# A change to a kernel

A Trainium2 kernel in raw Bass. Each change is traced through the code before it is run; then its result is given, and at the end why.

## The inputs

From the reference program:

~~~python
D_MODEL = 1024
BATCH = 1
SEQ = 512
DEPTH = 1
HG_HEADS = 4
HG_KDIM = 128
HG_VDIM = 128
HG_WIDTH = HG_HEADS * HG_KDIM
HG_CHUNK = 64
ATT_GROUPS = ((128, 1), (512, 4), (2048, 16))
ATT_HEADS_PER_GROUP = 4
ATT_HEAD_DIM = 128
N_ATT_HEADS = ATT_HEADS_PER_GROUP * len(ATT_GROUPS)
ATT_QKV_WIDTH = N_ATT_HEADS * ATT_HEAD_DIM
ATT_WIDTH = ATT_HEADS_PER_GROUP * ATT_HEAD_DIM
ATT_BLOCK = 128
ALIBI_MAX = 8.0
COL_WIDTHS = (HG_WIDTH, HG_WIDTH, HG_HEADS * HG_VDIM, HG_HEADS * HG_VDIM,
              ATT_QKV_WIDTH, ATT_QKV_WIDTH, ATT_QKV_WIDTH, D_MODEL, D_MODEL)
IN_COLS = sum(COL_WIDTHS)
D_FF = 2816
CONV_W = 3
N_MOD = 6
EPS = 1e-6
kernel_name = "hybrid_hgrn2_dilated_attn_convffn_adaln"
_drawn_inputs = setup_inputs
def setup_inputs(seed: int = 0) -> dict:
    key = jax.random.key(seed)
    ks = jax.random.split(key, 18)
    nrm = jax.random.normal
    f32 = jnp.float32
    D = D_MODEL
    return {
        "x": nrm(ks[0], (BATCH, SEQ, D), f32),
        "c": nrm(ks[1], (BATCH, D), f32),
        "w_ada": nrm(ks[2], (DEPTH, D, N_MOD * D), f32) * (0.5 * D ** -0.5),
        "b_ada": nrm(ks[3], (DEPTH, N_MOD * D), f32) * 0.01,
        "g_norm_mix": 1.0 + 0.02 * nrm(ks[4], (DEPTH, D), f32),
        "w_in": nrm(ks[5], (DEPTH, D, IN_COLS), f32) * D ** -0.5,
        "lb_logits": 0.1 * nrm(ks[6], (DEPTH + 1, HG_WIDTH), f32),
        "g_hg_norm": 1.0 + 0.02 * nrm(ks[7], (DEPTH, HG_HEADS, HG_VDIM), f32),
        "w_branch_a": nrm(ks[8], (DEPTH, HG_HEADS * HG_VDIM, D), f32) * (HG_HEADS * HG_VDIM) ** -0.5,
        "w_branch_b": nrm(ks[9], (DEPTH, ATT_WIDTH, D), f32) * ATT_WIDTH ** -0.5,
        "w_out": nrm(ks[10], (DEPTH, D, D), f32) * D ** -0.5,
        "g_norm_ffn": 1.0 + 0.02 * nrm(ks[11], (DEPTH, D), f32),
        "w_up": nrm(ks[12], (DEPTH, D, 2 * D_FF), f32) * D ** -0.5,
        "conv_w": nrm(ks[13], (DEPTH, CONV_W, D_FF), f32) * CONV_W ** -0.5,
        "conv_b": 0.01 * nrm(ks[14], (DEPTH, D_FF), f32),
        "w_down": nrm(ks[15], (DEPTH, D_FF, D), f32) * D_FF ** -0.5,
        "g_final": 1.0 + 0.02 * nrm(ks[16], (D,), f32),
    }
def setup_inputs(seed=0):
    import zlib
    import numpy as np
    out = dict(_drawn_inputs(seed))
    spreads = {}
    factors = {'b_ada': 3.143,
     'g_norm_mix': 4.412,
     'lb_logits': 8.0,
     'g_hg_norm': 7.074,
     'g_norm_ffn': 13.767,
     'conv_b': 39.059,
     'g_final': 8.287}
    for name, (base, spread) in spreads.items():
        noise = np.random.default_rng([zlib.crc32(name.encode()), seed]).standard_normal(out[name].shape)
        drawn = base * np.exp(spread * noise) if base else spread * noise
        out[name] = __import__('jax').numpy.asarray(drawn.astype(out[name].dtype))
    for name, factor in factors.items():
        out[name] = (out[name] * factor).astype(out[name].dtype)
    return out
~~~

## The kernel

This version passes the check below. Parts that the changes do not touch are left out, as marked.

~~~python
from contextlib import ExitStack
import numpy as np
import concourse.bass as bass
from concourse import mybir
F32 = mybir.dt.float32
F32R = mybir.dt.float32r
I8 = mybir.dt.int8
ALU = mybir.AluOpType
ACT = mybir.ActivationFunctionType
AX_X = mybir.AxisListType.X
P = 128
D = 1024
S = 512
KT = D // P
TT = S // P
HEADS = 4
# ... lines 17 to 24 left out
FT = D_FF // P
# ... lines 26 to 34 left out
U_GB = U_GA + 4
U_A = U_GB + 4
U_B = U_A + 2
U_OUT = U_B + 2
# ... lines 39 to 46 left out
SLOT_LEVEL = 6
SLOT_KDT, SLOT_UPD, SLOT_O, SLOT_SS = 12, 13, 15, 16
SLOT_STAT = U_PAIR + 3 * PAIRS + 2
# ... lines 50 to 87 stand in the diff
        if u >= 2:
            for t in range(tiles_of(u)):
                use(("g", u, t), "gemm")
        for name in small_products(u):
            use(name, "small")
    for half in range(2):
        for j in range(KT // 2):
            use(("xT2", half, j), "turn")
# ... lines 96 to 98 left out
        table[name] = (i, base[i])
# ... lines 100 to 103 left out
def tiles_of(u):
    if U_PAIR <= u < U_HG:
        p, what = divmod(u - U_PAIR, 3)
        return 4 if what == 2 and pair(p)[2] == 1 else 2
    if U_HI <= u < U_PAIR or U_A <= u < U_UP:
        return 4
    return 2
# ... lines 111 to 147 left out
BANKS = plan_banks()
# ... lines 149 to 156 left out
def layer_kernel(nc, x, c, w_ada, b_ada, g_norm_mix, w_in, lb_logits, g_hg_norm, w_branch_a, w_branch_b, w_out,
                 g_norm_ffn, w_up, conv_w, conv_b, w_down, g_final, out):
    with ExitStack() as ctx:
        BASE = 16512
        def at(name, kb, shape, dt=F32):
            return nc.alloc_sbuf_tensor_at(name, shape, dt, offset=BASE + int(kb * KB))
        raw = [at(f"w_raw{i}", 120 + 8 * i, [P, 2048]) for i in range(2)]
        whi = [at(f"w_hi{i}", 136 + 8 * i, [P, 2048], F32R) for i in range(2)]
        wlo = [at(f"w_lo{i}", 152 + 8 * i, [P, 2048], F32R) for i in range(2)]
        raw.append(at("w_raw_2", 48, [P, 2048]))
        whi.append(at("w_hi_2", 64, [P, 2048], F32R))
        wlo.append(at("w_lo_2", 72, [P, 2048], F32R))
        h_hi = at("h_hi", 168, [P, KT, S], F32R)
# ... lines 170 to 177 stand in the diff
        hp = at("hp", 16, [P, HEADS, S])
        hv = at("hv", 24, [P, TT, HW])
        dec = at("dec", 32, [P, HEADS, S])
# ... lines 181 to 191 left out
        ya_hi = at("ya_hi", 40, [P, HEADS, S], F32R)
        ya_lo = at("ya_lo", 48, [P, HEADS, S], F32R)
# ... lines 194 to 204 left out
        yb_hi = at("yb_hi", 64, [P, HEADS, S], F32R)
        yb_lo = at("yb_lo", 76, [P, HEADS, S], F32R)
# ... lines 207 to 221 left out
        squares = at("squares", 184, [P, TT, D])
# ... lines 223 to 226 left out
        B_ADA, G_MIX, G_FFN, G_HG, LB, N_VEC = 0, 48, 56, 64, 68, 76
        off = 200.0
        def small(name, cols, rows=P, dt=F32):
# ... lines 230 to 234 left out
        ones = small("ones", P)
# ... lines 236 to 240 left out
        vec_rows = small("vec_rows", P, N_VEC)
        conv_rows = small("conv_rows", P, 88)
        vec = small("vec", N_VEC)
        convc = small("convc", 88)
        mod = small("mod", 48)
        csig = small("csig", 8)
        csilu = small("csilu", 8)
        lbd = small("lbd", 4)
        lb = small("lb", 4)
        oml = small("oml", 4)
        a1 = small("a1", 8)
        a2 = small("a2", 8)
        gp = small("gp", 16)
        ssq = small("ssq", 12)
        ssp = small("ssp", 16)
        mean3 = small("mean3", 4)
        rstd = small("rstd", 12)
# ... lines 258 to 266 left out
        bank = [ctx.enter_context(nc.psum_tensor(f"bank{i}", [P, 512], F32)) for i in range(8)]
        def sem(name):
            return ctx.enter_context(nc.semaphore(name))
        full = [sem(f"bank_full{b}") for b in range(8)]
        free = [sem(f"bank_free{b}") for b in range(8)]
        raw_in = [sem(f"raw_in{i}") for i in range(2)]
        hi_done = sem("hi_done")
        share_in = [sem(f"share_in{j}") for j in range(KT // 2)]
        hi_share, lo_share = sem("hi_share"), sem("lo_share")
        lo_done = sem("lo_done")
        down_used = sem("down_used")
# ... lines 278 to 288 stand in the diff
        masks_done = sem("masks_done")
        consts = sem("consts")
        dchain = sem("dve_chain")
        glast_done = sem("glast_done")
        pchain = sem("pool_chain")
        csig_done, lbd_done = sem("csig_done"), sem("lbd_done")
        lb_done = sem("lb_done")
        sq_done = sem("sq_done")
        rstd_done = sem("rstd_done")
        xn_done = [sem("xn_act"), sem("xn_dve")]
        xn2_done = [sem(f"xn_ffn_tile{t}") for t in range(TT)]
        h2_tmp_done, h2_hi_done = sem("h2_tmp_done"), sem("h2_hi_done")
        h2_lo_done = [[sem(f"h2_lo_{eng}_half{half}") for eng in ("dve", "pool")] for half in range(2)]
# ... lines 302 to 307 stand in the diff
        f_done, logf_done = sem("f_done"), sem("logf_done")
        d1_done, e_done, z_done, p_done = sem("d1_done"), sem("e_done"), sem("z_done"), sem("p_done")
        eg_done, kdif_done, ke_done, kdec_done = sem("eg_done"), sem("kdif_done"), sem("ke_done"), sem("kdec_done")
        odd_done = sem("odd_done")
        osq_done, rs_done, yfull_done, yahi_done, yalo_done = (
            sem("osq_done"), sem("rs_done"), sem("yfull_done"), sem("yahi_done"), sem("yalo_done"))
# ... lines 314 to 316 left out
        ybfull_done, ybhi_done, yblo_done = sem("ybfull_done"), sem("ybhi_done"), sem("yblo_done")
# ... lines 318 to 325 left out
        def claim(eng, name):
            b, n = BANKS[name]
            if n:
                eng.wait_ge(free[b], n)
            return bank[b]
        def filled(ins, name):
            ins.then_inc(full[BANKS[name][0]], 1)
        def ready(eng, name):
            b, n = BANKS[name]
            eng.wait_ge(full[b], n + 1)
            return bank[b]
        def release(ins, name):
            ins.then_inc(free[BANKS[name][0]], 1)
# ... lines 339 to 346 stand in the diff
        def h2_part(half, k):
            return h_tmp2[k // 2 % 2][:, k % 2, HALF[half]]
# ... lines 349 to 354 left out
        def cols_of(w, c0):
            return w[0][:, bass.ds(c0, 256)].rearrange("(k p) c -> p k c", p=P)
        def unit_source(u):
            if u < U_PAIR:
                return cols_of(w_in, 256 * u)
            if u < U_HG:
                p, what = divmod(u - U_PAIR, 3)
                return cols_of(w_in, (C_AQ, C_AK, C_AV)[what] + 256 * p)
            if u < U_GA:
                return cols_of(w_in, C_HG + 256 * (u - U_HG))
            if u < U_A:
                return cols_of(w_in, C_GATES + 256 * (u - U_GA))
            if u < U_OUT:
                w, j = (w_branch_a, u - U_A) if u < U_B else (w_branch_b, u - U_B)
                return w[0][:, 512 * j:512 * j + 512].rearrange("(k p) c -> p k c", p=P)
            return cols_of(w_out, 256 * (u - U_OUT))
        x_tok = x[0].rearrange("(t p) d -> p t d", p=P)
# ... lines 372 to 374 left out
        def _(sp):
            def rows(dst, r0, src, n):
                sp.dma_start(dst[r0:r0 + n, :], src).then_inc(vec_in, 16)
            def load_unit(u, src, slot):
                sp.wait_ge(hi_done, u - 1)
                sp.wait_ge(lo_done, u - 1)
# ... lines 381 to 391 stand in the diff
                    rows(vec_rows, G_HG, g_hg_norm.rearrange("l h p -> (l h) p"), 4)
# ... lines 393 to 407 stand in the diff
                    sp.wait_ge(yblo_done, HEADS)
                    sp.dma_start(x1[:, :, :], x_tok).then_inc(x_again, 16)
# ... lines 410 to 420 stand in the diff
                load_unit(2 * i + U_UP + 1, cols_of(w_up, i * 256 + D_FF), 1)
            def down_rows(i):
                return w_down[0][bass.ds(i * 256, 256), :].rearrange("(k p) c -> p k c", p=P)
            with sp.Fori(0, FT // 4) as i:
# ... lines 425 to 427 left out
            for t in range(TT - 2):
                sp.wait_ge(y_done, t + 1)
                sp.dma_start(out_tok[:, t, :], x1[:, t, :]).then_inc(out_done, 16)
            for t, half in ((TT - 2, 1), (TT - 1, 0), (TT - 1, 1), (TT - 2, 0)):
                cols = slice(512 * half, 512 * half + 512)
                sp.wait_ge(y_last[2 * (t - TT + 2) + half], 1)
                sp.dma_start(out_tok[:, t, cols], x1[:, t, cols]).then_inc(out_done, 16)
            sp.wait_ge(out_done, 16 * (TT + 2))
        @block.gpsimd
        def _(pool):
            n_chain = [0]
            def link(ins):
                n_chain[0] += 1
                ins.then_inc(pchain, 1)
                pool.wait_ge(pchain, n_chain[0])
# ... lines 443 to 450 left out
            def inverse_root(first, n):
                cols = slice(first, first + n)
                link(pool.tensor_scalar(rstd[:, cols], ssq[:, cols], 1.0 / D, EPS, ALU.mult, ALU.add))
                pool.tensor_tensor(rstd[:, cols], rstd[:, cols], mhalf[:, 0:n], ALU.pow).then_inc(rstd_done, 1)
# ... lines 455 to 474 left out
            def low_h(k):
                pool.wait_ge(h_hi_done, k + 1)
                pool.tensor_tensor(h_lo[:, k, :], h_part(k), h_hi[:, k, :].bitcast(F32),
                                   ALU.subtract).then_inc(h_lo_done[1], 1)
            def low_h2(half, k):
                pool.wait_ge(h2_hi_done, half * KT + k + 1)
                pool.tensor_tensor(h_lo[:, k, HALF[half]], h2_part(half, k), h_hi[:, k, HALF[half]].bitcast(F32),
                                   ALU.subtract).then_inc(h2_lo_done[half][1], 1)
            def root2(t):
                pool.wait_ge(ssq_done, t + 1)
                pool.tensor_tensor(rstd[:, TT + t:TT + t + 1], ssq[:, TT + t:TT + t + 1], mhalf[:, 0:1],
                                   ALU.pow).then_inc(rstd_done, 1)
            def low_part(u, slot):
                pool.wait_ge(hi_done, u + 1)
                for i in range(4):
                    cols = slice(512 * i, 512 * i + 512)
# ... lines 491 to 519 stand in the diff
                low_part(u, u % 2)
                build_masks(levels)
# ... lines 522 to 539 left out
            def final_weight(t, cols):
                pool.wait_ge(x2_done, 2 * t + (2 if cols.stop == D else 1))
                pool.tensor_tensor(xg[:, t, cols], x1[:, t, cols], gf_row[:, cols], ALU.mult).then_inc(xg_done, 1)
            def last_root(t):
                col = 2 * TT + t
                pool.wait_ge(mean_last, t - (TT - 2) + 1)
                pool.tensor_tensor(rstd[:, col:col + 1], ssq[:, col:col + 1], mhalf[:, 0:1], ALU.pow).then_inc(rstd_done, 1)
            for t in range(TT - 2):
                final_weight(t, slice(0, D))
                pool.wait_ge(sq_done, TT + 2 * t + 2)
# ... lines 550 to 557 left out
        def _(act):
            def high_part(slot, landed, bufs=None):
                bufs = slot if bufs is None else bufs
                act.wait_ge(raw_in[slot], landed - 16)
                act.activation(whi[bufs][:, :], raw[bufs][:, :], ACT.Copy).then_inc(hi_done, 1)
            def unit_high(u):
# ... lines 564 to 570 stand in the diff
            b = ready(act, "cT")
            act.activation(csig[:, :], b[:, 0:KT], ACT.Sigmoid).then_inc(csig_done, 1)
            def first_h(j):
                act.wait_ge(mod1_done, j + 1)
                for k in (2 * j, 2 * j + 1):
                    b = ready(act, ("xT", 0, k))
                    if k >= 4:
# ... lines 578 to 617 stand in the diff
                    act.activation(hp[:, :, :], hp[:, :, :], ACT.Ln).then_inc(logf_done, 1)
                if SLOT_LEVEL <= u < SLOT_LEVEL + LEVELS:
# ... lines 620 to 634 left out
                if u == SLOT_SS + 1:
# ... lines 636 to 638 left out
                    for h in range(HEADS):
                        evacuated(act, ("ss", h))
                        act.activation(o_rs[:, h, :], o_rs[:, h, :], ACT.Exp, scale=-0.5).then_inc(rs_done, 1)
# ... lines 642 to 659 left out
                if SLOT_BC < u <= SLOT_BC + HEADS:
                    h = u - SLOT_BC - 1
                    act.wait_ge(ybfull_done, h + 1)
                    act.activation(yb_hi[:, h, :], og[:, 0, h, :], ACT.Copy).then_inc(ybhi_done, 1)
                if u in (SLOT_ROW + 1, SLOT_ROW + 2):
                    w = u - SLOT_ROW - 1
                    if w == 1:
                        act.wait_ge(yblo_done, HEADS)
# ... lines 668 to 678 left out
            def softmax_exp(p):
                g, h0, _ = pair(p)
# ... lines 681 to 705 left out
            def evacuate(u):
# ... lines 707 to 745 left out
                elif U_B <= u < U_OUT:
                    if u == U_B:
                        act.wait_ge(yblo_done, HEADS)
                    for t in range(4):
                        f = 4 * (u - U_B) + t
                        act.wait_ge(mfull_done, f + 1)
                        act.activation(m_hi[:, f, :], sgb[:, f, :], ACT.Copy).then_inc(mhi_done, 1)
                elif u >= U_OUT:
                    v = u - U_OUT
                    for t in range(TT):
# ... lines 756 to 761 left out
                        act.activation(xn_ffn[:, t, 256 * v:256 * v + 256], x1[:, t, 256 * v:256 * v + 256],
                                       ACT.Square, accum_out=ssp[:, 4 * t + v:4 * t + v + 1]).then_inc(ssp_done, 1)
            def xn_again(t, cols):
                act.wait_ge(rstd_done, 2 + t)
                act.activation(xn_ffn[:, t, cols], x1[:, t, cols], ACT.Copy,
                               scale=rstd[:, TT + t:TT + t + 1]).then_inc(xn2_done[t], 1)
            def high_h2(half, k):
# ... lines 769 to 774 left out
                act.activation(h_hi[:, k, HALF[half]], h2_part(half, k), ACT.Copy).then_inc(h2_hi_done, 1)
# ... lines 776 to 788 left out
            CW = convc[:, :]
            with act.Fori(0, FT // 2) as i:
                for t in range(2):
                    bk, n = BANKS[f"gate{t}"]
                    act.wait_ge(full[bk], i + (n + 1))
                    act.activation(conv[:, t, :], bank[bk][:, :], ACT.Identity,
                                   scale=CW[:, bass.ds(2 * i + (2 * FT + t), 1)],
# ... lines 796 to 801 left out
                for t in range(2):
                    bk, n = BANKS[f"val{t}"]
                    act.wait_ge(free[bk], i + (n + 1))
                    act.activation(act_hi[:, bass.ds(2 * i + t, 1), :].rearrange("p a s -> p (a s)"), gelu[:, t, :],
                                   ACT.Copy).then_inc(ahi_done, 1)
# ... lines 807 to 809 left out
            def scaled_out(t, cols, landed):
                act.wait_ge(xg_done, t + 1)
                act.activation(x1[:, t, cols], xg[:, t, cols], ACT.Copy,
                               scale=rstd[:, 2 * TT + t:2 * TT + t + 1]).then_inc(landed, 1)
            def square(t, half):
                act.wait_ge(x2_done, 2 * t + half + 1)
                cols = slice(512 * half, 512 * half + 512)
                act.activation(squares[:, t, cols], x1[:, t, cols], ACT.Square,
                               accum_out=ssp[:, 2 * t + half:2 * t + half + 1]).then_inc(sq_done, 1)
            for t in range(TT):
                square(t, 0)
                if t == TT - 1:
                    act.wait_ge(rstd_done, 2 + TT + t - 1)
                    scaled_out(t - 1, slice(512, D), y_last[1])
                square(t, 1)
                if 0 < t < TT - 1:
                    act.wait_ge(rstd_done, 2 + TT + t - 1)
                    scaled_out(t - 1, slice(0, D), y_done)
            act.wait_ge(rstd_done, 2 + TT + TT - 1)
            scaled_out(TT - 1, slice(0, 512), y_last[2])
        @block.tensor
        def _(pe):
            def mm(o, lhsT, rhs, start=True, stop=True, **kw):
                return pe.matmul(o, lhsT, rhs, start=start, stop=stop, **kw)
            def transpose(o, i):
                return pe.transpose(o, i, ident[0:i.shape[0], 0:i.shape[0]])
            pe.wait_ge(consts, 1)
# ... lines 837 to 856 stand in the diff
            def unit_parts(u, slot, width):
                pe.wait_ge(lo_done, u + 1)
                return [w[slot][:, :].rearrange("p (k c) -> p k c", c=width) for w in (whi, wlo)]
            def three_passes(o, lhs, rhs, k, last_k, start=None, skip=False):
                for i, (a, bb) in enumerate(((0, 0), (0, 1), (1, 0))):
                    ins = mm(o, lhs[a], rhs[bb], start=(k == 0 and i == 0) if start is None else start and i == 0,
                             stop=k == last_k and i == 2, skip_group_check=skip)
# ... lines 864 to 876 left out
            def turned(half):
                for j in range(KT // 2):
                    b = claim(pe, ("xT2", half, j))
                    for i in range(4):
                        k, t = 2 * j + i // 2, 2 * half + i % 2
                        if j == 0 and i < 2:
# ... lines 883 to 899 stand in the diff
                            token_tile(b[:, 0:256], parts, merged, plain_tokens(0), range(KT - 1))
                            b1 = claim(pe, ("g", u, 1))
                            token_tile(b1[:, 0:256], parts, merged, plain_tokens(1), range(KT - 1))
                        kts = range(KT - 1, KT) if u == U_OUT and t < 2 else range(KT)
                        if u == U_UP - 1 and t == TT - 1:
                            token_tile(b[:, 0:256], parts, merged, plain_tokens(t), range(KT // 2))
                            turned(0)
                            kts = range(KT // 2, KT)
# ... lines 908 to 928 left out
            def small(u):
# ... lines 930 to 956 left out
                if u in (SLOT_UPD, SLOT_UPD + 1):
                    for c in (range(4) if u == SLOT_UPD else range(4, NCHUNK - 1)):
                        t, rows = c // 2, slice(64 * (c % 2), 64 * (c % 2) + 64)
# ... lines 960 to 1039 left out
                if SLOT_BC <= u < SLOT_BC + HEADS:
# ... lines 1041 to 1043 left out
                    for g in range(NG):
                        b = claim(pe, ("bc", h, g))
                        rows = pick[:, h:h + 1].broadcast_to([HEADS, P])
# ... lines 1047 to 1057 left out
                if u in MOD_UNITS:
                    b = claim(pe, ("mod2", u))
                    for i, n in enumerate(MOD_UNITS[u]):
                        ins = modulation(b, 2 * i, n, part2[n % 4])
                    filled(ins, ("mod2", u))
            def growing_products(j, u):
                if j < KT // 2 - 1:
                    pe.wait_ge(lo_share, 2 * j + u + 1)
                else:
                    pe.wait_ge(lo_done, u + 1)
                parts = [w[u][:, :].rearrange("p (k c) -> p k c", c=256) for w in (whi, wlo)]
# ... lines 1069 to 1075 stand in the diff
                    if j == KT // 2 - 1:
# ... lines 1077 to 1095 stand in the diff
                    products(u)
                small(u)
            def two_banks(name):
                return [BANKS[f"{name}{t}"] for t in range(2)]
            def up_step(bks, parts, k, cols, last):
                for t, (bk, _) in enumerate(bks):
                    ins = three_passes(bank[bk][:, cols], [a[:, k, t * P:(t + 1) * P] for a in parts],
                                       [a[:, k, cols] for a in (h_hi, h_lo)], k, KT - 1, skip=True)
# ... lines 1104 to 1111 left out
            def first_values():
                hi, lo = (w[1][:, :].rearrange("p (k c) -> p k c", c=256) for w in (whi, wlo))
                pe.wait_ge(hi_done, U_UP + 2)
                for bk, n in two_banks("val"):
                    pe.wait_ge(free[bk], n)
                for k in range(KT):
                    for t, (bk, _) in enumerate(two_banks("val")):
                        for a in (h_hi, h_lo):
                            mm(bank[bk][:, :], hi[:, k, t * P:(t + 1) * P], a[:, k, :], k == 0 and a is h_hi, False,
                               skip_group_check=True)
                pe.wait_ge(lo_done, U_UP + 2)
                for t, (bk, _) in enumerate(two_banks("val")):
                    for k in range(KT):
                        ins = mm(bank[bk][:, :], lo[:, k, t * P:(t + 1) * P], h_hi[:, k, :], False, k == KT - 1,
                                 skip_group_check=True)
# ... lines 1127 to 1158 left out
        def _(dve):
            n_chain = [0]
            def link(ins):
                n_chain[0] += 1
                ins.then_inc(dchain, 1)
                dve.wait_ge(dchain, n_chain[0])
# ... lines 1165 to 1176 stand in the diff
                        dve.wait_ge(part_chain[k % 2], n_part[k % 2])
                        ins = stt(dst, unit[:, k, :], sc, dst, ALU.mult, ALU.add)
                    else:
                        ins = ts(dst, unit[:, k, :], sc, None, ALU.mult)
                    ins.then_inc(part_chain[k % 2], 1)
# ... lines 1182 to 1193 stand in the diff
            def low_h2(half, k):
# ... lines 1195 to 1227 stand in the diff
                b = ready(dve, ("xT2", half, k // 2))
                if k >= 4:
                    h2_low_wait(dve, half, k - 4)
                ins = ts(h2_part(half, k), b[:, 256 * (k % 2):256 * (k % 2) + 256], a2[:, k:k + 1], mod[:, 24 + k:25 + k],
                         ALU.mult, ALU.add)
                if k % 2:
                    release(ins, ("xT2", half, k // 2))
                else:
                    ins.then_inc(h2_tmp_done, 1)
            def small_results(u):
# ... lines 1238 to 1249 left out
                if u == max(MOD_UNITS) + 1:
# ... lines 1251 to 1254 left out
                    ts(gp[:, 8:16], mod[:, 40:48], 1.0, None, ALU.add).then_inc(gp_done, 1)
# ... lines 1256 to 1263 left out
                if u == SLOT_KDT:
# ... lines 1265 to 1268 left out
                    tt(dc, pc[:, :, CHUNK - 1:CHUNK].broadcast_to([P, HEADS * NCHUNK, CHUNK]), pc, ALU.subtract).then_inc(kdif_done, 1)
# ... lines 1270 to 1549 left out
            CW = convc[:, :]
# ... lines 1551 to 1615 left out
~~~

## The check

Each version is built for the chip and then run in the instruction-level simulator with its race detector on. The run must end, and the outputs must be finite and agree with the reference within bounds. A version can fail by a data race, a semaphore race, a deadlock, NaN or inf, wrong values, a read of memory that it has not written, or a refusal by the build. The simulator fills memory that was never written with NaN and refuses most reads of bytes that still belong to an earlier tile.

## Change 1, to the kernel above

~~~diff
--- before.py
+++ after.py
@@ -50,38 +50,33 @@
 SLOT_BC = SLOT_STAT + 3
 SLOT_ROW = U_A
 MOD_FIRST = 8
-MOD_KTS = 5
-START = (("ada", 0), ("x", 0), ("vec", 0), ("xn", 0), ("ada", 4), ("share", 0), ("ada", 1), ("h", 0), ("ada", 5), ("share", 1),
-         ("ada", 2), ("h", 1), ("ada", 6), ("share", 2), ("ada", 3), ("h", 2), ("ada", 7), ("share", 3), ("h", 3), ("unit", 2))
+PE_SLICES = (0, 2, 0, 0)
 MOD_SLOT, MOD_TWICE = 17, (19, 20, 22, 23, 26)
 MOD_UNITS = {}
 for _u in range(MOD_SLOT, MOD_SLOT + 11):
     _n = MOD_FIRST + sum(len(v) for v in MOD_UNITS.values())
     MOD_UNITS[_u] = tuple(range(_n, _n + (2 if _u in MOD_TWICE else 1)))
-START_ADA = [n for step, n in START if step == "ada"]
 def pair(p):
     g = p // 2
     return g, 2 * (p % 2), ORDER[g]
 def score_banks(p):
     return 2 if p // 2 == 0 else 1
 def plan_banks():
-    uses, table, turn = [0] * 8, {}, {"gemm": 0, "small": 0, "start": 0, "fourth": 0, "turn": 0}
+    uses, table, turn = [0] * 8, {}, {"gemm": 0, "small": 0, "rows": 0, "start": 0, "mod1": 0, "fourth": 0, "turn": 0}
     def use(name, pool):
-        banks = {"gemm": (0, 1, 2), "small": (3, 4, 5, 6, 7), "start": (3, 4, 5, 6), "fourth": (7,),
+        banks = {"gemm": (0, 1, 2), "small": (3, 4, 5, 6, 7), "rows": (2,), "start": (3, 4),
+                 "mod1": (5,), "fourth": (7,),
                       "turn": (4, 5, 6, 7)}[pool]
         b = banks[turn[pool] % len(banks)]
         turn[pool] += 1
         table[name] = (b, uses[b])
         uses[b] += 1
-    use("cT", "start")
-    use("vec", "start")
-    for k in range(2):
+    use("cT", "mod1")
+    use("vec", "rows")
+    for k in range(KT):
         use(("xT", 0, k), "start")
     for j in range(KT // 2):
-        use(("mod1", j), "start")
-        if j < KT // 2 - 1:
-            for k in (2 * j + 2, 2 * j + 3):
-                use(("xT", 0, k), "start")
+        use(("mod1", j), "mod1")
     for u, t, pool in ((0, 0, "gemm"), (0, 1, "gemm"), (1, 0, "gemm"), (1, 1, "fourth")):
         use(("g", u, t), pool)
     for u in range(U_UP):
@@ -170,8 +165,8 @@
         h_lo = at("h_lo", 184, [P, KT, S], F32R)
         x_in = at("x_in", 0, [P, TT, D])
         xn_in = at("xn_in", 16, [P, TT, D])
-        ada = [at(f"ada{i}", 32 + 8 * i, [P, KT, 256]) for i in range(MOD_FIRST)]
-        part = at("part", 96, [P, 4, 256])
+        ada = [at(f"ada{j}", 32 + 16 * j, [P, KT, 512]) for j in range(KT // 2)]
+        part = at("part", 96, [P, 2, 512])
         h_tmp = at("h_tmp", 100, [P, 4, S])
         hq = at("hq", 0, [P, HEADS, S])
         hk = at("hk", 8, [P, HEADS, S])
@@ -278,11 +273,10 @@
         x_in_s = [sem(f"x_landed{t}") for t in range(TT)]
         x_again = sem("x_again")
         c_in, vec_in = sem("c_in"), sem("vec_in")
-        ada_in = [sem(f"ada_in{i}") for i in range(MOD_FIRST)]
+        ada_in = [[sem(f"ada_in{j}_{half}") for half in range(2)] for j in range(KT // 2)]
+        pair_done = sem("ada_pair_summed")
         ada2_in = [sem(f"ada2_in{i}") for i in range(2)]
         part_done = sem("part_done")
-        scaled_done = sem("scaled_done")
-        rest_done = sem("rest_done")
         mod1_done = sem("mod1_done")
         part_chain = [sem("part_chain0"), sem("part_chain1")]
         gf_in = sem("gf_in")
@@ -302,6 +296,7 @@
         mean3_done = sem("mean3_done")
         h_hi_done = sem("h_hi_done")
         h_lo_done = [sem("h_lo_even"), sem("h_lo_odd")]
+        h_lo_last = sem("h_lo_last")
         ssp_done = sem("ssp_done")
         ssq_done = sem("ssq_done")
         sig_done = sem("sig_done")
@@ -339,8 +334,6 @@
         def evacuated(eng, name):
             b, n = BANKS[name]
             eng.wait_ge(free[b], n + 1)
-        def scaled_before(n):
-            return START_ADA.index(n) * (KT - MOD_KTS)
         def h_part(k):
             return h_tmp[:, k % 4, :]
         HALF = [slice(0, S // 2), slice(S // 2, S)]
@@ -381,11 +374,15 @@
                 width = src.shape[2]
                 sp.dma_start(raw[slot][:, :].rearrange("p (k c) -> p k c", c=width), src).then_inc(raw_in[slot], 16)
             sp.dma_start(c_rows[:, :], c.rearrange("b (k p) -> (b k) p", p=P)).then_inc(c_in, 16)
-            for step, n in START:
-                if step == "x":
-                    for t in range(TT):
-                        sp.dma_start(x_in[:, t, :], x_tok[:, t, :]).then_inc(x_in_s[t], 16)
-                if step == "vec":
+            for t in range(TT):
+                sp.dma_start(x_in[:, t, :], x_tok[:, t, :]).then_inc(x_in_s[t], 16)
+            for j in range(KT // 2):
+                for half in range(2):
+                    ks = slice(4 * half, 4 * half + 4)
+                    for i in range(2):
+                        sp.dma_start(ada[j][:, ks, 256 * i:256 * i + 256],
+                                     cols_of(w_ada, D * i + 256 * j)[:, ks, :]).then_inc(ada_in[j][half], 16)
+                if j == 0:
                     rows(vec_rows, B_ADA, b_ada.rearrange("l (k p) -> (l k) p", p=P), 48)
                     rows(vec_rows, G_MIX, g_norm_mix.rearrange("l (k p) -> (l k) p", p=P), 8)
                     rows(vec_rows, G_FFN, g_norm_ffn.rearrange("l (k p) -> (l k) p", p=P), 8)
@@ -393,15 +390,11 @@
                     rows(vec_rows, LB, lb_logits.rearrange("l (k p) -> (l k) p", p=P), 8)
                     rows(conv_rows, 0, conv_w.rearrange("l j (k p) -> (l j k) p", p=P), 66)
                     rows(conv_rows, 66, conv_b.rearrange("l (k p) -> (l k) p", p=P), 22)
-                if step == "ada":
-                    sp.dma_start(ada[n][:, :, :], cols_of(w_ada, 256 * n)).then_inc(ada_in[n], 16)
-                if step == "share":
-                    for u in range(2):
-                        sp.dma_start(raw[u][:, 512 * n:512 * n + 512].rearrange("p (k c) -> p k c", c=256),
-                                     unit_source(u)[:, 2 * n:2 * n + 2, :]).then_inc(share_in[n], 16)
-                if step == "unit":
-                    sp.wait_ge(part_done, 5)
-                    sp.dma_start(raw[2][:, :].rearrange("p (k c) -> p k c", c=256), unit_source(n)).then_inc(raw_in[0], 16)
+                for u in range(2):
+                    sp.dma_start(raw[u][:, 512 * j:512 * j + 512].rearrange("p (k c) -> p k c", c=256),
+                                 unit_source(u)[:, 2 * j:2 * j + 2, :]).then_inc(share_in[j], 16)
+            ready(sp, ("mod1", 1))
+            sp.dma_start(raw[2][:, :].rearrange("p (k c) -> p k c", c=256), unit_source(2)).then_inc(raw_in[0], 16)
             for u in range(U_UP):
                 if u == U_B + 2:
                     ready(sp, ("g", U_B - 1, 3))
@@ -410,11 +403,11 @@
                     sp.dma_start(gf_row[:, :], g_final.rearrange("(a d) -> a d", a=1).broadcast_to([P, D])).then_inc(gf_in, 16)
                 if u >= 3:
                     load_unit(u, unit_source(u), u % 2)
-                if u == MOD_SLOT:
+                if u - 1 == MOD_SLOT:
                     ready(sp, ("o", HEADS - 1))
-                for n in MOD_UNITS.get(u, ()):
+                for n in MOD_UNITS.get(u - 1, ()):
                     if n >= MOD_FIRST + 2:
-                        sp.wait_ge(part_done, n - 1)
+                        sp.wait_ge(part_done, n - MOD_FIRST - 1)
                     sp.dma_start(ada2[n % 2][:, :, :], cols_of(w_ada, 256 * n)).then_inc(ada2_in[n % 2], 16)
             with sp.Fori(0, FT // 2) as i:
                 load_unit(2 * i + U_UP, cols_of(w_up, i * 256), 0)
@@ -491,29 +484,21 @@
                     ins = pool.tensor_tensor(wlo[slot][:, cols], raw[slot][:, cols], whi[slot][:, cols].bitcast(F32),
                                              ALU.subtract)
                 ins.then_inc(lo_done, 1)
-            for step, n in START:
-                if step == "ada":
-                    unit = ada[n]
-                    for k in range(MOD_KTS + 1, KT):
-                        pool.wait_ge(scaled_done, scaled_before(n) + k - MOD_KTS + 1)
-                        ins = pool.tensor_tensor(unit[:, MOD_KTS, :], unit[:, MOD_KTS, :], unit[:, k, :], ALU.add)
-                        if k < KT - 1:
-                            link(ins)
-                    ins.then_inc(rest_done, 1)
-                if step == "x":
-                    pool.wait_ge(sq_done, TT)
-                    inverse_root(0, TT)
-                if step == "share":
-                    for u in range(2):
-                        cols = slice(512 * n, 512 * n + 512)
-                        if n < KT // 2 - 1:
-                            pool.wait_ge(hi_share, 2 * n + u + 1)
-                        else:
-                            pool.wait_ge(hi_done, u + 1)
-                        pool.tensor_tensor(wlo[u][:, cols], raw[u][:, cols], whi[u][:, cols].bitcast(F32),
-                                           ALU.subtract).then_inc(lo_share if n < KT // 2 - 1 else lo_done, 1)
-                if step == "h":
-                    low_h(2 * n + 1)
+            pool.wait_ge(sq_done, TT)
+            inverse_root(0, TT)
+            def low_share(j, u):
+                cols = slice(512 * j, 512 * j + 512)
+                if j < KT // 2 - 1:
+                    pool.wait_ge(hi_share, 2 * j + u + 1)
+                else:
+                    pool.wait_ge(hi_done, u + 1)
+                pool.tensor_tensor(wlo[u][:, cols], raw[u][:, cols], whi[u][:, cols].bitcast(F32),
+                                   ALU.subtract).then_inc(lo_share if j < KT // 2 - 1 else lo_done, 1)
+            for j in range(KT // 2):
+                low_share(j, 0)
+                low_share(j, 1)
+                if j < KT // 2 - 1:
+                    low_h(2 * j + 1)
             low_part(2, 2)
             build_distances()
             for u, levels in ((3, (0,)), (4, (1, 2)), (5, (3, 4, 5))):
@@ -564,7 +549,7 @@
                 if u > U_DOWN + 1:
                     act.wait_ge(down_used, u - 1 - U_DOWN)
                 elif u == 2:
-                    act.wait_ge(part_done, 4)
+                    ready(act, ("mod1", 2))
                 elif u > 2:
                     ready(act, ("g", u - 2, tiles_of(u - 2) - 1))
                 high_part(u % 2, 16 * (u // 2 + 1), 2 if u == 2 else None)
@@ -578,40 +563,31 @@
                         act.wait_ge(h_lo_done[k % 2], (k - 4) // 2 + 1)
                     release(act.activation(h_part(k), b[:, :], ACT.Identity, scale=a1[:, k:k + 1],
                                            bias=mod[:, k:k + 1]), ("xT", 0, k))
-                for k in (2 * j, 2 * j + 1):
                     evacuated(act, ("xT", 0, k))
                     act.activation(h_hi[:, k, :], h_part(k), ACT.Copy).then_inc(h_hi_done, 1)
+            def high_share(j, u):
+                cols = slice(512 * j, 512 * j + 512)
+                act.activation(whi[u][:, cols], raw[u][:, cols],
+                               ACT.Copy).then_inc(hi_share if j < KT // 2 - 1 else hi_done, 1)
             act.wait_ge(consts, 1)
             act.activation(pick[:, :], ident[0:HEADS, 0:HEADS], ACT.Copy).then_inc(pick_done, 1)
             evacuated(act, "cT")
-            for step, n in START:
-                if step == "ada":
-                    act.wait_ge(ada_in[n], 16)
-                    for k in range(MOD_KTS, KT):
-                        act.activation(ada[n][:, k, :], ada[n][:, k, :], ACT.Copy,
-                                       scale=csilu[:, k:k + 1]).then_inc(scaled_done, 1)
-                if step == "x":
-                    for t in range(TT):
-                        act.wait_ge(x_in_s[t], 16)
-                        act.activation(squares[:, t, :], x_in[:, t, :], ACT.Square,
-                                       accum_out=ssq[:, t:t + 1]).then_inc(sq_done, 1)
-                if step == "xn":
-                    act.wait_ge(rstd_done, 1)
-                    for t in range(TT // 2):
-                        act.activation(xn_in[:, t, :], x_in[:, t, :], ACT.Copy, scale=rstd[:, t:t + 1]).then_inc(xn_done[0], 1)
-                if step == "share":
-                    if n == 1:
-                        act.wait_ge(lbd_done, 1)
-                        act.activation(lb[:, :], lbd[:, :], ACT.Sigmoid).then_inc(lb_done, 1)
-                    act.wait_ge(share_in[n], 16 * 2)
-                    for u in range(2):
-                        cols = slice(512 * n, 512 * n + 512)
-                        act.activation(whi[u][:, cols], raw[u][:, cols],
-                                       ACT.Copy).then_inc(hi_share if n < KT // 2 - 1 else hi_done, 1)
-                if step == "unit":
-                    unit_high(n)
-                if step == "h":
-                    first_h(n)
+            for t in range(TT):
+                act.wait_ge(x_in_s[t], 16)
+                act.activation(squares[:, t, :], x_in[:, t, :], ACT.Square, accum_out=ssq[:, t:t + 1]).then_inc(sq_done, 1)
+            act.wait_ge(rstd_done, 1)
+            for t in range(TT - 1):
+                act.activation(xn_in[:, t, :], x_in[:, t, :], ACT.Copy, scale=rstd[:, t:t + 1]).then_inc(xn_done[0], 1)
+            for j in range(KT // 2):
+                act.wait_ge(share_in[j], 16 * 2)
+                high_share(j, 0)
+                high_share(j, 1)
+                if j == KT // 2 - 1:
+                    unit_high(2)
+                first_h(j)
+                if j == 0:
+                    act.wait_ge(lbd_done, 1)
+                    act.activation(lb[:, :], lbd[:, :], ACT.Sigmoid).then_inc(lb_done, 1)
             def small_results(u):
                 if u == SLOT_DIAG:
                     act.wait_ge(f_done, HEADS)
@@ -837,20 +813,36 @@
             pe.wait_ge(c_in, 16)
             b = claim(pe, "cT")
             filled(transpose(b[:, 0:KT], c_rows[:, :]), "cT")
-            pe.wait_ge(vec_in, 16 * 7)
-            b = claim(pe, "vec")
-            transpose(b[:, 0:N_VEC], vec_rows[:, :])
-            filled(transpose(b[:, N_VEC:N_VEC + 88], conv_rows[:, :]), "vec")
+            def vector_rows():
+                pe.wait_ge(vec_in, 16 * 7)
+                b = claim(pe, "vec")
+                transpose(b[:, 0:N_VEC], vec_rows[:, :])
+                filled(transpose(b[:, N_VEC:N_VEC + 88], conv_rows[:, :]), "vec")
             def modulation(b, col, n, sums):
-                pe.wait_ge(part_done, n + 1)
+                pe.wait_ge(part_done, n - MOD_FIRST + 1)
                 for t in range(2):
                     ins = mm(b[:, col + t:col + t + 1], sums[:, t * P:(t + 1) * P], ones[:, 0:1])
                 return ins
+            def own_slices(j):
+                b = claim(pe, ("mod1", j))
+                for k in range(PE_SLICES[j]):
+                    if k == 0:
+                        pe.wait_ge(ada_in[j][0], 16 * 2)
+                    for t in range(4):
+                        mm(b[:, t:t + 1], ada[j][:, k, t * P:(t + 1) * P], csilu[:, k:k + 1], k == 0 and t == 0, False,
+                           skip_group_check=True)
+            def first_modulation(j):
+                b = bank[BANKS["mod1", j][0]]
+                pe.wait_ge(pair_done, j + 1)
+                for t in range(4):
+                    ins = mm(b[:, t:t + 1], part[:, j % 2, t * P:(t + 1) * P], ones[:, 0:1], not PE_SLICES[j] and t == 0,
+                             True, skip_group_check=True)
+                filled(ins, ("mod1", j))
             def transposed_x(k):
                 b = claim(pe, ("xT", 0, k))
                 if k == 0:
-                    pe.wait_ge(xn_done[0], TT // 2)
-                    pe.wait_ge(xn_done[1], TT // 2)
+                    pe.wait_ge(xn_done[0], TT - 1)
+                    pe.wait_ge(xn_done[1], 1)
                 for t in range(TT):
                     ins = transpose(b[:, t * P:(t + 1) * P], xn_in[:, t, k * P:(k + 1) * P])
                 filled(ins, ("xT", 0, k))
@@ -883,17 +875,45 @@
                             pe.wait_ge(xn2_done[t], 2 if t == TT - 1 else 1)
                         ins = transpose(b[:, i * P:(i + 1) * P], xn_ffn[:, t, k * P:(k + 1) * P])
                     filled(ins, ("xT2", half, j))
+            def first_two_tiles(u, width):
+                slot = 2 if u == 2 else u % 2
+                hi, lo = (w[slot][:, :].rearrange("p (k c) -> p k c", c=width) for w in (whi, wlo))
+                tokens_out = tiles_of(u) == 4 and u < U_A
+                a_hi, a_lo = (h_hi, h_lo) if u < U_A else (ya_hi, ya_lo) if u < U_B else (yb_hi, yb_lo)
+                kts = KT if u < U_A else HEADS
+                pe.wait_ge(hi_done, u + 1)
+                if u == U_A:
+                    pe.wait_ge(yalo_done, HEADS)
+                if u == U_B:
+                    pe.wait_ge(yblo_done, HEADS)
+                def one_pass(t, k, w, a, start, stop):
+                    tile, o = slice(t * P, (t + 1) * P), bank[BANKS["g", u, t][0]]
+                    if tokens_out:
+                        return mm(o[:, 0:256], a[:, k, tile], w[:, k, :], start, stop, skip_group_check=True)
+                    return mm(o[:, :], w[:, k, tile], a[:, k, :], start, stop, skip_group_check=True)
+                for t in range(2):
+                    claim(pe, ("g", u, t))
+                    for k in range(kts):
+                        one_pass(t, k, hi, a_hi, k == 0, False)
+                        one_pass(t, k, hi, a_lo, False, False)
+                pe.wait_ge(lo_done, u + 1)
+                for t in range(2):
+                    for k in range(kts):
+                        ins = one_pass(t, k, lo, a_hi, False, k == kts - 1)
+                    filled(ins, ("g", u, t))
             def products(u):
                 hT = (h_hi, h_lo)
                 n = tiles_of(u)
                 width = 512 if U_A <= u < U_OUT else 256
+                if u < U_OUT:
+                    first_two_tiles(u, width)
+                    if n == 2:
+                        return
                 parts = unit_parts(u, 2 if u == 2 else u % 2, width)
                 for t in range(n):
+                    if u < U_OUT and t < 2:
+                        continue
                     b = claim(pe, ("g", u, t))
-                    if u == U_A and t == 0:
-                        pe.wait_ge(yalo_done, HEADS)
-                    if u == U_B and t == 0:
-                        pe.wait_ge(yblo_done, HEADS)
                     if u >= U_OUT:
                         merged = (m_hi, m_lo)
                         if u == U_OUT and t == 0:
@@ -1069,7 +1089,9 @@
                 for t in range(2):
                     b = claim(pe, ("g", u, t)) if j == 0 else bank[BANKS["g", u, t][0]]
                     for k in (2 * j, 2 * j + 1):
-                        if t == 0:
+                        if t == 0 and k == KT - 1:
+                            pe.wait_ge(h_lo_last, 1)
+                        elif t == 0:
                             pe.wait_ge(h_lo_done[k % 2], k // 2 + 1)
                         ins = three_passes(b[:, :], [w[:, k, t * P:(t + 1) * P] for w in parts],
                                            [a[:, k, :] for a in (h_hi, h_lo)], k, KT - 1, skip=True)
@@ -1077,19 +1099,17 @@
                         filled(ins, ("g", u, t))
             for k in range(2):
                 transposed_x(k)
+            vector_rows()
+            own_slices(0)
             for j in range(KT // 2):
-                b = claim(pe, ("mod1", j))
-                for i in range(2):
-                    n = 2 * j + i
-                    ins = modulation(b, 2 * i, n, part[:, n % 4, :])
-                filled(ins, ("mod1", j))
+                first_modulation(j)
                 if j:
-                    growing_products(j - 1, 0)
                     growing_products(j - 1, 1)
                 if j < KT // 2 - 1:
                     for k in (2 * j + 2, 2 * j + 3):
                         transposed_x(k)
-            growing_products(KT // 2 - 1, 0)
+                    own_slices(j + 1)
+                growing_products(j, 0)
             growing_products(KT // 2 - 1, 1)
             for u in range(U_UP):
                 if u >= 2:
@@ -1165,12 +1185,11 @@
             tt, ts, stt = dve.tensor_tensor, dve.tensor_scalar, dve.scalar_tensor_tensor
             b = ready(dve, "cT")
             dve.wait_ge(csig_done, 1)
-            ins = tt(csilu[:, :], csig[:, :], b[:, 0:KT], ALU.mult)
-            release(ins, "cT")
+            release(tt(csilu[:, :], csig[:, :], b[:, 0:KT], ALU.mult), "cT")
             evacuated(dve, "cT")
             n_part = [0, 0]
-            def partial_sums(unit, sums, kts=KT, rest=0):
-                for k in range(kts):
+            def partial_sums(unit, sums):
+                for k in range(KT):
                     dst = sums if k % 2 == 0 else unit[:, 1, :]
                     sc = csilu[:, k:k + 1]
                     if k >= 2:
@@ -1182,12 +1201,35 @@
                     n_part[k % 2] += 1
                 for i in range(2):
                     dve.wait_ge(part_chain[i], n_part[i])
-                ins = tt(sums, sums, unit[:, 1, :], ALU.add)
-                if rest:
-                    link(ins)
-                    dve.wait_ge(rest_done, rest)
-                    ins = tt(sums, sums, unit[:, kts, :], ALU.add)
-                ins.then_inc(part_done, 1)
+                tt(sums, sums, unit[:, 1, :], ALU.add).then_inc(part_done, 1)
+            def pair_sums(j):
+                acc, own = bank[6][:, :], PE_SLICES[j]
+                if j:
+                    dve.wait_ge(pair_done, j)
+                if j >= 2:
+                    ready(dve, ("mod1", j - 2))
+                for k in range(own, KT):
+                    if k == own or k == 4:
+                        dve.wait_ge(ada_in[j][k // 4], 16 * 2)
+                    sc = csilu[:, k:k + 1]
+                    if k == own:
+                        link(ts(acc, ada[j][:, k, :], sc, None, ALU.mult))
+                    elif k < KT - 1:
+                        link(stt(acc, ada[j][:, k, :], sc, acc, ALU.mult, ALU.add))
+                    else:
+                        stt(part[:, j % 2, :], ada[j][:, k, :], sc, acc, ALU.mult, ALU.add).then_inc(pair_done, 1)
+                    if j and k == own + 1:
+                        modulated(j - 1)
+                    if j and k == own + 3:
+                        low_h(2 * j - 2)
+            def modulated(j):
+                b = ready(dve, ("mod1", j))
+                cols, scales = slice(2 * j, 2 * j + 2), slice(KT + 2 * j, KT + 2 * j + 2)
+                tt(mod[:, cols], b[:, 0:2], vec[:, B_ADA + 2 * j:B_ADA + 2 * j + 2], ALU.add)
+                release(tt(mod[:, scales], b[:, 2:4], vec[:, B_ADA + KT + 2 * j:B_ADA + KT + 2 * j + 2], ALU.add), ("mod1", j))
+                evacuated(dve, ("mod1", j))
+                stt(a1[:, cols], mod[:, scales], 1.0, vec[:, G_MIX + 2 * j:G_MIX + 2 * j + 2], ALU.add,
+                    ALU.mult).then_inc(mod1_done, 1)
             def low_h(k):
                 dve.wait_ge(h_hi_done, k + 1)
                 tt(h_lo[:, k, :], h_part(k), h_hi[:, k, :].bitcast(F32), ALU.subtract).then_inc(h_lo_done[k % 2], 1)
@@ -1195,33 +1237,22 @@
                 dve.wait_ge(h2_hi_done, half * KT + k + 1)
                 tt(h_lo[:, k, HALF[half]], h2_part(half, k), h_hi[:, k, HALF[half]].bitcast(F32),
                    ALU.subtract).then_inc(h2_lo_done[half][0], 1)
+            dve.wait_ge(rstd_done, 1)
+            t = TT - 1
+            dve.wait_ge(x_in_s[t], 16)
+            ts(xn_in[:, t, :], x_in[:, t, :], rstd[:, t:t + 1], None, ALU.mult).then_inc(xn_done[1], 1)
             for j in range(KT // 2):
-                for i in range(2):
-                    n = j + i * KT // 2
-                    dve.wait_ge(ada_in[n], 16)
-                    if j >= 2:
-                        ready(dve, ("mod1", j - 2))
-                    partial_sums(ada[n], part[:, (2 * j + i) % 4, :], MOD_KTS, START_ADA.index(n) + 1)
-                    if i == 0 and j:
-                        low_h(2 * j - 2)
-                    elif i == 0:
-                        dve.wait_ge(rstd_done, 1)
-                        for t in range(TT // 2, TT):
-                            dve.wait_ge(x_in_s[t], 16)
-                            ts(xn_in[:, t, :], x_in[:, t, :], rstd[:, t:t + 1], None, ALU.mult).then_inc(xn_done[1], 1)
+                pair_sums(j)
                 if j == 0:
                     b = ready(dve, "vec")
                     link(dve.tensor_copy(vec[:, :], b[:, 0:N_VEC]))
                     release(dve.tensor_copy(convc[:, :], b[:, N_VEC:N_VEC + 88]), "vec")
                     tt(lbd[:, :], vec[:, LB:LB + 4], vec[:, LB + 4:LB + 8], ALU.subtract).then_inc(lbd_done, 1)
-                b = ready(dve, ("mod1", j))
-                cols, scales = slice(2 * j, 2 * j + 2), slice(KT + 2 * j, KT + 2 * j + 2)
-                tt(mod[:, cols], b[:, 0:2], vec[:, B_ADA + 2 * j:B_ADA + 2 * j + 2], ALU.add)
-                release(tt(mod[:, scales], b[:, 2:4], vec[:, B_ADA + KT + 2 * j:B_ADA + KT + 2 * j + 2], ALU.add), ("mod1", j))
-                evacuated(dve, ("mod1", j))
-                stt(a1[:, cols], mod[:, scales], 1.0, vec[:, G_MIX + 2 * j:G_MIX + 2 * j + 2], ALU.add,
-                    ALU.mult).then_inc(mod1_done, 1)
+            modulated(KT // 2 - 1)
             low_h(KT - 2)
+            k = KT - 1
+            dve.wait_ge(h_hi_done, k + 1)
+            tt(h_lo[:, k, :], h_part(k), h_hi[:, k, :].bitcast(F32), ALU.subtract).then_inc(h_lo_last, 1)
             dve.wait_ge(lb_done, 1)
             link(ts(oml[:, :], lb[:, :], -1.0, 1.0, ALU.mult, ALU.add))
             def make_h2(half, k):
~~~

### Trace

**Step 1. Hunks, in order.**
- Constants: `START` and `MOD_KTS` go, `PE_SLICES = (0, 2, 0, 0)` comes. Bank pools become "rows" (2), "start" (3, 4), "mod1" (5).
- SBUF: `ada` becomes four 16 KiB tiles, `part` becomes [P, 2, 512].
- Semaphores: `ada_in[j][half]`, `pair_done`, `h_lo_last` come; `scaled_done`, `rest_done` go. `scaled_before` goes.
- SP: straight-line start order; unit 2 gated on `("mod1", 1)`; `MOD_UNITS` loads one unit later; `part_done` counts from `MOD_FIRST`.
- Pool: loses the rest sums and `low_h(7)`.
- ACT: loses the scaling; three xn tiles; `unit_high(2)` now precedes `first_h(3)`.
- PE: `vector_rows`, `own_slices`, `first_modulation`, `first_two_tiles`; new interleaving.
- DVE: `pair_sums` with an accumulator in bank 6, `modulated`, last low part of h.

**Step 2. Space.** ada[j] is 8·512·4 = 16384 bytes, so the four tiles cover 32..96 KiB. `part` is 4096 bytes at 96..100; `h_tmp` is 8 KiB at 100..108. raw[2] (48..56) lies on ada[1]; whi[2] and wlo[2] (64..80) lie on ada[2].

**Step 3. Can unit 2 overwrite live ada bytes?** SP does `ready(sp, ("mod1", 1))`. Bank 5 is used by cT (0) and mod1 j (j+1), so the wait is full[5] >= 3. PE fills that after `pair_done` >= 2, hence after DVE's last read of ada[1], and after PE's own earlier reads in `own_slices(1)`. ACT waits `ready(act, ("mod1", 2))`, full[5] >= 4, after `pair_done` 3, so ada[2] is free. Pool's wlo[2] write follows `hi_done` >= 3. `raw_in[0]` 16 matches `landed - 16` = 16.

**Step 4. Is the accumulator in bank 6 legal and ordered?** `stt(acc, ada[j][:, k, :], sc, acc, ...)` has one SBUF tensor and one PSUM tensor. The Trainium skill's PSUM page allows VectorE at most one tensor input from PSUM, with 4-byte writes; both hold, and 512 fp32 is exactly one bank. Each step is wrapped in `link`, which waits for completion before the next read. Across trips, `dve.wait_ge(pair_done, j)` covers the last `stt`. Bank 6 is not in the plan until a small product, whose first claim has n = 0 and no wait. Is PE then unordered against DVE? PE passed `pair_done` >= 4 in `first_modulation(3)` before any `small(u)`; that line orders it.

**Step 5. Modulation sums.** j = 0: DVE sums k = 0..7, waiting 32 on each half at k = 0 and 4. j = 1: PE takes k = 0, 1 after 32 on half 0; DVE starts at k = 2, half 0, then half 1 at k = 4. Nothing is summed twice. PE's first matmul there has start true; the other columns find cleared bits and overwrite; k = 1 adds. `first_modulation(1)` uses start false throughout and adds. For the other j, t = 0 starts and t = 1..3 overwrite. This is the `has_written` rule of the skill's PSUM page. Columns 0..1 are shift and 2..3 scale, as `cols_of(w_ada, D * i + 256 * j)` lays them. csilu is ordered before PE by cT's `release`, which `claim` of mod1 0 awaits. part slot j % 2 is reused after `ready(dve, ("mod1", j - 2))`.

**Step 6. Start-up deadlock?**
- PE transposes x 0, 1 after xn counts 3 and 1, which ACT and DVE supply. `vec_in` reaches 112 from seven row DMAs.
- j = 0: DVE finishes pair 0, copies vec, enters pair 1; at k = 3 `modulated(0)` finds mod1 0 filled. ACT's `first_h(0)` frees banks 3 and 4, so `transposed_x(2)` proceeds. `own_slices(1)` needs free[5] >= 2, from `modulated(0)`. At k = 5 DVE does `low_h(0)`; `growing_products(0, 0)` then runs.
- j = 2: PE's claim for x 6 needs `first_h(2)`, hence `modulated(2)` in pair 3 at k = 1. That needs mod1 2, filled earlier. `low_h(4)` comes at k = 3.
- j = 3: `first_modulation(3)`, then `growing_products(2, 1)` with lo_share 6; the last slices wait `h_lo_last`. ACT's `unit_high(2)` needs mod1 2 and unit 2's load, which SP gates on mod1 1. No cycle remains.

**Step 7. h_lo counts.** Pool gives odd k = 1, 3, 5, count 3; PE's k = 5 needs 3. ACT at k = 7 needs 2. k = 7 is moved to `h_lo_last` on both sides.

**Step 8. Waits lost with Pool's `low_h(7)`.** Previously `h_hi_done` >= 8 stood before `low_part(2, 2)` and `build_distances()`. Now Pool reaches the latter after `hi_done` 3, which `unit_high(2)` raises before `first_h(3)`. ada[3], part and h_tmp can still be live. Does `build_distances` write into 80..108 KiB? Its lines and target's placement are left out, so no conflict can be shown. `build_masks` from u = 3 follows `ready(act, ("g", 1, 1))`, after all start-up reads.

**Step 9. `first_two_tiles`.** Both tiles of a unit are claimed before either is filled. In the three-bank rotation their predecessors belong to earlier units, already filled, so evacuation does not need this unit. A four-tile unit's t = 3 reuses t = 0's bank, filled by then. Products hi·hi, hi·lo, lo·hi are the same three. `hi_done` u+1 and `lo_done` u+1 precede the reads; slot reuse waits on the last tile's fill, after all weight reads. yalo and yblo waits are retained. g(1, 0) on bank 2 waits for vec's release. The replaced tile forms at lines 908 to 928 are left out; tile shapes agree with `tiles_of`.

**Step 10. Late modulation.** n = 8 needs `part_done` 1. SP's wait for n = 10 is 1, which means n = 8 was consumed; n = 23 waits 14, so n = 21 was. Unit 17's load follows `load_unit(18)`, whose waits need units through 16 only. At u = 20 the waits are 1 and 2, from units 17 and 18, loaded at u = 18 and 19. The chain always points backward.

**Step 11. Overlay of squares on h_lo.** Pool waits `sq_done` 4 before its root; DVE's first `low_h` follows `rstd_done`. That closes the overlap at 184..200 KiB.

**Step 12. Weighing.** No printed line yields a fault. The riskiest new access is the bank 6 accumulator, unplanned and unclaimed, closed by `pe.wait_ge(pair_done, j + 1)`. The residual doubt is a race from the earlier `build_distances`, which unseen placement would decide. The forecast is a pass.

Verdict before the run: it passes the check (chance of passing: 77 in 100).

### Result

The version passed the check. It also gave the right result on a Trainium2 chip.

## Why change 1 passed

A near version failed with a data race:

~~~text
RaceCondition: Single-core race (core 0)
WRITE(bank6) without proper synchronization with prior op READ(bank6) which is DVE instruction #23, but this WRITE is only synchronized with DVE instructions through #22.
[cut]
~~~

From that version to this one:

~~~diff
--- before.py
+++ after.py
@@ -1205,4 +1205,6 @@
             def pair_sums(j):
                 acc, own = bank[6][:, :], PE_SLICES[j]
+                if j:
+                    dve.wait_ge(pair_done, j)
                 if j >= 2:
                     ready(dve, ("mod1", j - 2))
~~~

Every partial sum of `pair_sums` goes through one accumulator, `acc = bank[6][:, :]`. Steps before `k = KT - 1` use `link`, which waits on `dchain`. The last step, `stt(part[:, j % 2, :], ..., acc, ...)`, reads bank 6 and increments only `pair_done`. The next call begins with `ts(acc, ...)`, which overwrites bank 6. For j = 1..3 the line `dve.wait_ge(pair_done, j)` orders that write behind the read.

The near version lacks exactly this line. Its message names a WRITE of bank 6 ordered only through DVE instruction #22, while the prior READ is #23. The likely pair is the last `stt` of pair 1, whose completion goes to `pair_done`, against the first `ts` of pair 2. After pair 0, `link(dve.tensor_copy(vec[:, :], ...))` already waits on a later vector instruction. Counting the vector engine's compute instructions from 1, the last `stt` of pair 1 is #23 and its last linked `stt` is #22. The message does not print the instructions. Program order on the vector queue did not satisfy the checker; `ready(dve, ("mod1", j - 2))` names only earlier pairs, so it cannot cover pair j - 1.

The deciding rule comes from the message: an overwrite of bytes on the vector engine must be synchronized with the earlier reader; a wait on that reader or on a later vector compute instruction does it, and so does an explicit drain. The Trainium skill's Vector page says a DRAIN holds the next op, but is no data-visibility fence. How the near version behaves on the chip is not run; the passing version gave the right result there.

The trace in hindsight. Step 4 decided it: it named `dve.wait_ge(pair_done, j)` as covering the last `stt`. The same step says "Each step is wrapped in `link`", which is false: in pair 0, seven of eight steps are, and k = 7 increments `pair_done` instead. Step 12 says the accumulator is "closed by `pe.wait_ge(pair_done, j + 1)`"; that line orders only PE, and the near run shows the DVE wait closes the reuse between pairs. Step 8 rested on left-out placements for `build_distances`; the pass settles that doubt in the simulator. Step 9 left the old tile forms unseen. The sums 16384 bytes, `lo_share` 6 and `part_done` 14 recount correctly.

To carry over. When a loop reuses one PSUM accumulator on the vector engine and its last reader increments a different semaphore from the chained steps, check that the next trip's first write waits on that semaphore.
